# A change to a kernel

A Trainium2 kernel in Tile. Each change is traced through the code before it is run; then its result is given, and at the end why.

## The inputs

From the reference program:

~~~python
D_MODEL = 1024
BATCH = 1
SEQ = 256
DEPTH = 2
N_MIXERS = 2
ROPE_THETA = 500000.0
ROT_DIM = 16
Q_BLOCK = 128
NORM_EPS = 1e-6
NEG_INF = -1e30
DA_HEAD_DIM = 64
DA_V_DIM = 2 * DA_HEAD_DIM
DA_HEADS = D_MODEL // DA_V_DIM
NSA_HEAD_DIM = 64
NSA_HEADS = D_MODEL // NSA_HEAD_DIM
NSA_KV_GROUPS = 2
NSA_HEADS_PER_GROUP = NSA_HEADS // NSA_KV_GROUPS
NSA_CMP_BLOCK = 32
NSA_CMP_STRIDE = 16
NSA_CMP_HIDDEN = 4 * NSA_HEAD_DIM
NSA_SEL_BLOCK = 64
NSA_TOP_N = 16
NSA_WINDOW = 512
NSA_FORCE = 1e4
NSA_IN_DIM = NSA_HEADS * NSA_HEAD_DIM + 6 * NSA_KV_GROUPS * NSA_HEAD_DIM + 3 * NSA_HEADS
MOE_GROUPS = 4
MOE_EXPERTS_PER_GROUP = 8
MOE_EXPERTS = MOE_GROUPS * MOE_EXPERTS_PER_GROUP
MOE_TOP_K = 2
MOE_HIDDEN = D_MODEL // 4
HEAD_DIM = 64
D_MIX = D_MODEL
GROUP_W = D_MIX // 4
N_HEADS_A = GROUP_W // HEAD_DIM
N_HEADS_B = GROUP_W // HEAD_DIM
N_GROUPS_C = 4
N_GROUPS_D = 4
MOBA_BLOCK = 256
MOBA_TOPK = 3
QBLOCK = 128
ROPE_DIM = HEAD_DIM // 4
SGU_CHUNK = 128
D_FF = 2816
def setup_inputs(seed=0):
    out = dict(first_inputs(seed))
    for name, value in second_inputs(seed + 1).items():
        if name != "x":
            out[name + "_2"] = value
    return out
def setup_inputs(seed=0):
    import zlib
    import numpy as np
    out = dict(_drawn_inputs(seed))
    spreads = {}
    factors = {'diff_lambda': 7.032,
     'diff_subln_g': 4.088,
     'nsa_cmp_pos': 27.484,
     'nsa_cmp_b1': 31.457,
     'moe_b_group': 22.791,
     'moe_b_expert': 22.981,
     'b_forget_2': 64.0,
     'sgu_ln_g_2': 8.0,
     'sgu_ln_b_2': 31.315,
     'sgu_b_2': 3.593,
     'conv_b_2': 6.704,
     'pool_scale_2': 3.676}
    for name, (base, spread) in spreads.items():
        noise = np.random.default_rng([zlib.crc32(name.encode()), seed]).standard_normal(out[name].shape)
        drawn = base * np.exp(spread * noise) if base else spread * noise
        out[name] = __import__('jax').numpy.asarray(drawn.astype(out[name].dtype))
    for name, factor in factors.items():
        out[name] = (out[name] * factor).astype(out[name].dtype)
    return out
~~~

## The kernel

This version passes the check below. Parts that the changes do not touch are left out, as marked.

~~~python
import math
from contextlib import ExitStack
import numpy as np
import concourse.bass as bass
import concourse.tile as tile
from concourse import mybir
F32 = mybir.dt.float32
F32R = mybir.dt.float32r
BF16 = mybir.dt.bfloat16
I32 = mybir.dt.int32
U32 = mybir.dt.uint32
AF = mybir.ActivationFunctionType
OP = mybir.AluOpType
AX = mybir.AxisListType
PSUM = bass.MemoryType.PSUM
S = 256
D = 1024
KT = D // 128
# ... lines 19 to 24 left out
NE = 32
# ... lines 26 to 47 left out
NS = 4
ND = NE - NS
# ... lines 50 to 56 left out
STATIC = [_pair(ND, ND + 1), _pair(ND + 2, ND + 3)]
# ... lines 58 to 65 left out
def shape_constants():
# ... lines 67 to 97 left out
    for g, win in enumerate(POOL_WINDOWS):
# ... lines 99 to 105 left out
def emit(tc, A, out, dbg=None):
# ... lines 107 to 109 left out
    with ctx:
        cons = ctx.enter_context(tc.tile_pool(name="cons", bufs=1))
        wp = ctx.enter_context(tc.tile_pool(name="wp", bufs=RING))
        sp = ctx.enter_context(tc.tile_pool(name="sp", bufs=2))
        hp = ctx.enter_context(tc.tile_pool(name="hp", bufs=8))
        tp = ctx.enter_context(tc.tile_pool(name="tp", bufs=2))
        ps = ctx.enter_context(tc.tile_pool(name="ps", bufs=4, space=PSUM))
        def con(shape, name, dt=F32):
            return cons.tile(shape, dt, name=name, tag=name)
        def heap(shape, name, dt=F32):
            return hp.tile(shape, dt, name=name, tag="heap")
        def tmp(shape, name, dt=F32, bufs=None):
            n = int(np.prod(shape[1:])) * (2 if dt == BF16 else 4)
            if n > 1024:
                assert n <= 2048, (name, n)
                return tp.tile(shape, dt, name=name, tag="t2k", bufs=T2)
            if n > 384:
                return tp.tile(shape, dt, name=name, tag="t1k", bufs=T1)
            return tp.tile(shape, dt, name=name, tag=name, bufs=bufs or 2)
        def bank(shape, name, tag="ps", dt=F32):
            return ps.tile(shape, dt, name=name, tag=tag, bufs=4)
# ... lines 131 to 133 left out
        mm = nc.tensor.matmul
        def copy(o, i, eng=0):
            if eng == 0:
                act(o, i, AF.Copy)
            else:
                dve.tensor_copy(o, i)
        vec = heap([128, N_VEC, 128], "vec")
        pool.memset(vec[:, 0, :], 0.0)
        pool.memset(vec[:, 1:, :], 0.0)
        cf = con([128, C_END], "cf")
        nc.sync.dma_start(cf, A["const_f"])
        xn = heap([128, 2, D], "xn")
# ... lines 146 to 169 left out
        ident = cf[:, C_ID:C_ID + 128]
        identb = con([128, 128], "identb", BF16)
        dve.tensor_copy(identb, ident)
        negb = con([128, 128], "negb", BF16)
        dve.tensor_copy(negb, cf[:, C_NEG:C_NEG + 128])
        uinc = cf[:, C_UINC:C_UINC + 128]
        ustrb = con([128, 128], "ustrb", BF16)
        dve.tensor_sub(ustrb, uinc, ident)
        onesb = con([128, 128], "onesb", BF16)
        dve.memset(onesb, 1.0)
        ones = con([128, 128], "ones")
        dve.memset(ones, 1.0)
        b32 = con([128, 64], "b32", BF16)
        dve.memset(b32, 32.0)
        keyb = con([1, 96], "keyb", BF16)
        dve.tensor_copy(keyb, cf[0:1, C_KR:C_KR + 96])
        mean1 = con([128, 128], "mean1")
        dve.memset(mean1, 1.0 / D)
        mean2 = con([128, 1], "mean2")
        dve.memset(mean2, 1.0 / 128)
        epsc = con([128, 2], "epsc")
        dve.memset(epsc[:, 0:1], EPS)
        dve.memset(epsc[:, 1:2], LN_EPS)
        vecT = con([128, N_VEC * 128], "vecT")
        def vector_columns(t):
            p = bank([128, 128], "pvec")
            nc.tensor.transpose(p, vec[:, t, :], ident)
# ... lines 197 to 200 left out
        XT = con([128, KT, S], "XT")
        for k2 in range(KT // 2):
            p = bank([128, 2, S], "pxt")
            for kk in range(2):
                for b in range(2):
                    k = 2 * k2 + kk
                    nc.tensor.transpose(p[:, kk, b * 128:(b + 1) * 128], xn[:, b, k * 128:(k + 1) * 128], ident)
            copy(XT[:, 2 * k2:2 * k2 + 2, :], p, k2 % 2)
# ... lines 209 to 212 left out
        def split(w, shape):
# ... lines 214 to 216 left out
            for i in range(NSPLIT):
                s = slice(i * n, i * n + n)
                act(hi[:, s, :], w[:, s, :], AF.Copy)
                dve.tensor_sub(lo[:, s, :], w[:, s, :], hi[:, s, :])
            return hi, lo
        def hilo(src, shape, name):
            hi = heap(shape, name + "h", F32R)
            lo = heap(shape, name + "l", F32R)
# ... lines 225 to 231 left out
        def proj_nat(hh, hl, W, groups, evac, fill=None):
            for c0, n in groups:
                pt = []
                for half in range(2):
                    w = wload(kp(W[512 * half:512 * half + 512, c0:c0 + n]), [128, 4, n])
                    wh, wl = split(w, [128, 4, n])
                    for b in range(2):
                        if half == 0:
                            pt.append(bank([128, n], "pn", "acc"))
                        for kk in range(4):
                            k = 4 * half + kk
                            t = slice(b * 128, b * 128 + 128)
                            mm3(pt[b], hh[:, k, t], hl[:, k, t], wh[:, kk, :], wl[:, kk, :],
# ... lines 245 to 249 left out
        def proj_T(hh, hl, chunk, evac, fill=None, korder=tuple(range(KT)), post=None):
            for j in range(4):
# ... lines 252 to 254 left out
                for k in korder:
                    for m in range(2):
                        c = slice(m * 128, m * 128 + 128)
# ... lines 258 to 267 left out
        modT = [con([128, 6, KT], f"modT{i}") for i in range(DEPTH)]
        cR = con([128, KT, 32], "cR")
        def cond():
            ca = tmp([128, KT], "ca")
            act(ca, VC("c", 0, KT), AF.Silu)
            dve.tensor_copy(cR, ca[:, :, None].to_broadcast([128, KT, 32]))
        def ada(i, v):
            box = []
            def step(c):
                w = wload(kp(A["ada_w"][i][256 * c:256 * c + 256, v * D:v * D + D]), [128, 2, D])
                if c == 0:
                    box.append(bank([128, 256], "pada"))
                p = box[0]
                for kk in range(2):
                    k = 2 * c + kk
                    for j in range(4):
                        mm(p[32 * j:32 * j + 32, :], cR[:, k, :], w[:, kk, 256 * j:256 * j + 256], start=(k == 0),
# ... lines 285 to 287 left out
                row = tmp([128, 256], "adarow")
                act(row, p, AF.Copy)
                p2 = bank([128, 2, 128], "padaT")
                for h in range(2):
                    nc.tensor.transpose(p2[:, h, :], row[:, h * 128:(h + 1) * 128], ident)
                o = modT[i][:, v, :].rearrange("p (i h) -> p i h", h=2)
                src = p2.rearrange("p h (i q) -> p i h q", q=32)[:, :, :, 0]
                bias = VC(f"ada_b{i}", v * KT, KT).rearrange("p (i h) -> p i h", h=2)
                dve.tensor_add(o, src, bias)
            return [lambda c=c: step(c) for c in range(4)]
        def preload(func, after):
            d = tmp([128, 1], "preload")
            act(d, after, func, scale=0.0, bias=epsc[:, 0:1])
        def sum_squares(p, sq, src, k2, start):
            act(sq[:, 2 * k2:2 * k2 + 2, :], src[:, 2 * k2:2 * k2 + 2, :], AF.Square)
            for k in (2 * k2, 2 * k2 + 1):
                for b in range(2):
                    mm(p[:, b:b + 1], sq[:, k, 128 * b:128 * b + 128], mean1[:, 0:1],
                       start=(start and k == 0 and b == 0), stop=(k == KT - 1), skip_group_check=True)
        def rstd_cols(p, eps_col):
            sd = tmp([128, 2], "sd")
            act(sd, p, AF.Sqrt, bias=epsc[:, eps_col:eps_col + 1])
            rt = tmp([128, 2], "rt")
            dve.reciprocal(rt, sd)
            return rt
        def rstd_of(src, eps_col):
            sq = heap([128, KT, S], "sq")
            p = bank([128, 2], "pss")
            for k2 in range(KT // 2):
                sum_squares(p, sq, src, k2, True)
            rt = rstd_cols(p, eps_col)
            r = bank([128, S], "prs")
            for b in range(2):
                nc.tensor.transpose(r[:, b * 128:(b + 1) * 128], rt[:, b:b + 1].to_broadcast([128, 128]), ident)
            return r
        def affine(o, x, scale, bias, on_dve):
            if on_dve:
                dve.tensor_scalar(o, x, scale, bias, op0=OP.mult, op1=OP.add)
            else:
                act(o, x, AF.Identity, scale=scale, bias=bias)
        def mod_scale(i, which):
            a = tmp([128, KT], "nscale")
            dve.scalar_tensor_tensor(a, modT[i][:, 3 * which + 1, :], 1.0, VC("norm_g", (2 * i + which) * KT, KT),
                                     op0=OP.add, op1=OP.mult)
            return a
        def mod_norm(i):
            a = mod_scale(i, 0)
            sh = modT[i][:, 0, :]
            r = rstd_of(XT, 0)
            h = heap([128, KT, S], "h")
            hh, hl = hilo(None, [128, KT, S], "h")
            for k in range(KT):
                dve.scalar_tensor_tensor(h[:, k, :], XT[:, k, :], a[:, k:k + 1], r, op0=OP.mult, op1=OP.mult)
                act(hh[:, k, :], h[:, k, :], AF.Identity, bias=sh[:, k:k + 1])
                dve.scalar_tensor_tensor(hl[:, k, :], h[:, k, :], sh[:, k:k + 1], hh[:, k, :], op0=OP.add,
                                         op1=OP.subtract)
            return hh, hl
        def add_gated(gate):
            def evac(m, p):
                dve.scalar_tensor_tensor(XT[:, m, :], p, gate[:, m:m + 1], XT[:, m, :], op0=OP.mult, op1=OP.add)
            return evac
        def rope(v, heads, cos2, sin2, eng):
            t1 = tmp([128, 8, 16], "rot1")[:, :heads, :]
            t2 = tmp([128, 8, 16], "rot2")[:, :heads, :]
            eng.tensor_mul(t2[:, :, 0:8], v[:, :, 8:16], sin2[:, None, 0:8].to_broadcast([128, heads, 8]))
            eng.tensor_mul(t2[:, :, 8:16], v[:, :, 0:8], sin2[:, None, 8:16].to_broadcast([128, heads, 8]))
            eng.tensor_mul(t1, v[:, :, 0:16], cos2[:, None, :].to_broadcast([128, heads, 16]))
            eng.tensor_add(v[:, :, 0:16], t1, t2)
        cs1 = con([128, 2, 2, 16], "cs1")
        def rope_tables():
# ... lines 358 to 362 left out
            for b in range(2):
                dve.tensor_scalar(ang[:, b, :], cf[:, C_INVF:C_INVF + 8], pf[:, b:b + 1], None, op0=OP.mult)
            n = tmp([128, 2, 8], "angn")
            dve.tensor_scalar(n, ang, 1.0 / (2 * math.pi), MAGIC, op0=OP.mult, op1=OP.add)
# ... lines 367 to 369 left out
            c3 = math.floor((2 * math.pi - c1 - c2) * 2 ** 27) / 2 ** 27
            c4 = 2 * math.pi - c1 - c2 - c3
            for c in (c1, c2, c3, c4):
                dve.scalar_tensor_tensor(ang, n, -c, ang, op0=OP.mult, op1=OP.add)
# ... lines 374 to 376 left out
            dve.tensor_scalar(q[:, :, 0, :], ang, math.pi / 2, None, op0=OP.add)
            w = tmp([128, 2, 8], "angw")
            dve.tensor_scalar(w, q[:, :, 0, :], math.pi, -2 * math.pi, op0=OP.is_gt, op1=OP.mult)
# ... lines 380 to 385 left out
            dve.tensor_scalar(cs1[:, :, 1, 0:8], sc[:, :, 1, :], -1.0, None, op0=OP.mult)
            dve.tensor_copy(cs1[:, :, 1, 8:16], sc[:, :, 1, :])
        def scores(qT, kz, tag):
            s1 = bank([128, 2, 256], "s1", tag)
            mm(s1, qT[:, 128:256], kz, start=True, stop=False, skip_group_check=True)
            s0 = bank([128, 2, 128], "s0", tag)
# ... lines 392 to 435 left out
        def diff_attention(hh, hl, gate, fill, before_out):
# ... lines 437 to 469 left out
            def head_scores(h):
                s0, s1 = scores(qT[:, h, :], kz[h // 4][:, h % 4, :, :], "acc")
# ... lines 472 to 480 left out
            def head_out(h, pp):
# ... lines 482 to 488 left out
                sq = tmp([128, S], "dsq")
# ... lines 490 to 522 left out
        def nsa_attention(hh, hl, gate, fill, before_out):
# ... lines 524 to 526 left out
            KZ = heap([128, 2, 2, S], "nkz")
            pool.memset(KZ, 0.0)
            XK = heap([128, 2, 1024], "ncx")
            X = XK[:, 0].rearrange("p (j m c) -> p j m c", j=2, m=16)
# ... lines 531 to 558 left out
            for j in range(2):
# ... lines 560 to 564 left out
                for g in range(2):
                    for half in range(2):
                        rows = slice(64 * half, 64 * half + 64)
# ... lines 568 to 586 left out
            pc = bank([128, 2, 2, 2, 32], "pchT")
# ... lines 588 to 656 left out
            def head_scores(h, g):
                s0, s1 = scores(qT[:, h, :], KZ[:, g], "acc")
# ... lines 659 to 719 left out
        def slots(tag, n):
            return [{"w": wp, "whi": sp, "wlo": sp, "heap": hp}[tag].tile([128, 2048], F32, name="ew", tag=tag)
                    for _ in range(n)]
# ... lines 723 to 733 left out
        def router(i):
# ... lines 735 to 743 left out
            as2 = tmp([128, 2, 8], "as2", bufs=1)
# ... lines 745 to 748 left out
            for k in range(KT):
                mm(pb, sh[:, k:k + 1].to_broadcast([128, 128]), wr[i][:, k, :], start=(k == 0), stop=(k == KT - 1))
# ... lines 751 to 753 left out
            def take(k2):
                if not box:
                    box.extend([bank([128, 2, LG + 1], "plg"), heap([128, KT, S], "sq")])
                pl, sq = box
                for k in (2 * k2, 2 * k2 + 1):
                    for b in range(2):
                        mm(pl[:, b, 0:LG], XT[:, k, 128 * b:128 * b + 128], wra[:, k, :], start=(k == 0 and b == 0),
                           stop=(k == KT - 1), skip_group_check=True)
                sum_squares(pl[:, :, LG], sq, XT, k2, False)
            return as2, lgb, box, take
        def moe(i, gate, prepared):
            as2, lgb, (pl, _), _ = prepared
# ... lines 766 to 768 left out
            for b in range(2):
                dve.scalar_tensor_tensor(lg[:, b, :], pl[:, b, 0:LG], rt[:, b:b + 1], lgb, op0=OP.mult, op1=OP.add)
            hn = [heap([128, 2, D], f"hn{s}", F32R) for s in "hl"]
            xs = heap([128, 2, D], "xs")
            for b in range(2):
                for c in range(2):
                    p = bank([128, 512], "phn")
                    for q in range(4):
                        nc.tensor.transpose(p[:, q * 128:(q + 1) * 128], XT[:, 4 * c + q, b * 128:(b + 1) * 128], ident)
                    pv = p.rearrange("t (p k) -> t k p", k=KT)
                    hv, lv, xv = (x[:, b, :].rearrange("t (k p) -> t k p", k=KT)[:, :, 64 * c:64 * c + 64]
                                  for x in (*hn, xs))
                    act(xv, pv, AF.Copy, scale=rt[:, b:b + 1])
                    act(hv, xv, AF.Copy)
                    pool.tensor_sub(lv, xv, hv)
            iota = cf[:, C_IOTA:C_IOTA + 256]
            gv, gf = top8(lg[:, :, 0:8], "tg")
            other = tmp([128, 2, 4], "other", bufs=1)
            for b in range(2):
                dve.tensor_scalar(other[:, b, :], iota[:, 0:4], gf[:, b, 0:1], -3e38, op0=OP.not_equal, op1=OP.mult)
            le = tmp([128, 2, 32], "le", bufs=1)
            b4 = [128, 2, 4, 8]
            dve.tensor_add(le.rearrange("p b (g e) -> p b g e", e=8),
                           lg[:, :, 8:LG].rearrange("p b (g e) -> p b g e", e=8),
                           other[:, :, :, None].to_broadcast(b4))
            ev_, ef = top8(le, "te")
            o1 = tmp([128, 2, 32], "o1", bufs=1)
            memb = tmp([128, 2, 2, 32], "memb", BF16, bufs=1)
            for b in range(2):
                dve.tensor_scalar(o1[:, b, :], iota[:, 0:32], ef[:, b, 0:1], None, op0=OP.is_equal)
            for c in range(2):
                for b in range(2):
                    dve.scalar_tensor_tensor(memb[:, b, c, :], iota[:, 0:32], ef[:, b, 1:2], o1[:, b, :],
                                             op0=OP.is_equal, op1=OP.add)
            pq = bank([64, 40], "pcnt")
            for b in range(2):
                mm(pq[:, 0:32], b32, memb[:, b, 0, :], start=(b == 0), stop=False, skip_group_check=True)
            mm(pq[:, 0:32], onesb[0:1, 0:64], keyb[:, 0:32], start=False, stop=True, skip_group_check=True)
            for b in range(2):
                mm(pq[:, 32:33], memb[:, b].rearrange("p c e -> p (c e)"), b32[:, 0:1], start=False, stop=False,
                   skip_group_check=True)
            mm(pq[:, 32:33], keyb[:, 32:96], onesb[0:1, 0:1], start=False, stop=True, skip_group_check=True)
            for b in range(2):
                mm(pq[:, 33:34], memb[:, b].rearrange("p c e -> p (c e)"), onesb[:, 0:1], start=False, stop=(b == 1),
# ... lines 813 to 818 left out
            dve.tensor_reduce(erank, krow, axis=AX.X, op=OP.add)
            Q2 = tmp([64, 64], "Q2", bufs=1)
            dve.tensor_scalar(Q2, cf[0:64, C_IB:C_IB + 64], erank, None, op0=OP.is_equal)
# ... lines 822 to 825 left out
            dve.tensor_copy(ids, pid)
            short = tmp([1, 32], "short", bufs=1)
            dve.tensor_sub(short, pid[:, 1, :], cf[0:1, C_CAP:C_CAP + 32])
            over = tmp([1, 4], "over", bufs=1)
            for c, (lo, hi) in enumerate([(0, NE)] + REST_RANKS):
                dve.tensor_reduce(over[:, c:c + 1], short[:, lo:hi], axis=AX.X, op=OP.max)
# ... lines 832 to 837 stand in the diff
            pt = tmp([128, 2], "ptop", bufs=1)
            dve.tensor_reduce(pt, eg[:, :, 0:4], axis=AX.X, op=OP.add)
            dve.reciprocal(pt, pt)
            e2 = tmp([128, 2], "e2", bufs=1)
            dve.tensor_sub(e2, ev_[:, :, 1], ev_[:, :, 0])
            act(e2, e2, AF.Exp)
            den = tmp([128, 2], "den", bufs=1)
            dve.tensor_scalar(den, e2, 1.0, None, op0=OP.add)
            dve.reciprocal(den, den)
# ... lines 847 to 859 stand in the diff
                dve.tensor_scalar(o1[:, b, :], o1[:, b, :], wt[:, 0, b:b + 1], None, op0=OP.mult)
                dve.scalar_tensor_tensor(rc[:, b, 1, :], o2[:, b, :], wt[:, 1, b:b + 1], o1[:, b, :], op0=OP.mult,
                                         op1=OP.add)
            prT = bank([64, 2, 128], "prcT")
            for b in range(2):
                nc.tensor.transpose(prT[:, b, :], rc[:, b].rearrange("p c e -> p (c e)"), ident)
            rcT = tmp([64, 2, 128], "rcT")
            act(rcT, prT, AF.Copy)
# ... lines 868 to 871 left out
            rk = tmp([128, 2, 32], "rk", bufs=1)
            dve.tensor_copy(rk, prs[:, :, 0, :])
            c3 = tmp([128, 2, 32, 3], "c3", BF16, bufs=1)
            rem = tmp([128, 2, 32], "rem", bufs=1)
            dve.tensor_copy(rem, prs[:, :, 1, :])
            for c in range(3):
                dve.tensor_copy(c3[:, :, :, c], rem)
                if c < 2:
                    dve.tensor_sub(rem, rem, c3[:, :, :, c])
            acc = [bank([128, 2, S], "acc", "acc") for _ in range(4)]
            started = [False]
            def reg(c, r, engine):
# ... lines 884 to 935 stand in the diff
                if (nm, r) in statics:
                    return statics[nm, r]
                if slot[0] == 0:
                    new = slots("whi", 2) + slots("wlo", 2)
                    both = new + ring
                    js = [j % len(both) for j in range(3 * NE - len(statics) - TAIL)]
# ... lines 942 to 946 left out
                if r >= ND:
                    return eload(w, nm, i, slice(r - ND, r - ND + 1), nc.sync)
                kw = {"cond": reg(1, r, SP) > 0} if r >= COND else {}
                return eload(w, nm, i, bass.ds(reg(0, r, SP), 1), nc.sync, **kw)
            def experts(blocks):
                return list(dict.fromkeys(b[2] for b in blocks))
            def glu(P, p):
                blocks, hg, PT, cws = P
                sg = tmp([128, 256], "sg")
                act(sg, p[:, 0, :], AF.Silu)
                a = tmp([128, 2, 128], "aa")
                dve.scalar_tensor_tensor(a.rearrange("r f p -> r p f"), sg.rearrange("r (p f) -> r p f", f=2), cws,
                                         p[:, 1, :].rearrange("r (p f) -> r p f", f=2), op0=OP.mult, op1=OP.mult)
                return blocks, a, PT
            def up(P):
                blocks, hg = P[:2]
                p = bank([128, 2, 256], "pgu")
                if covered(blocks) < 128:
                    dve.memset(p, 0.0)
                w = [{r: load(nm, r) for r in experts(blocks)} for nm in ("gate", "up")]
                for g in range(2):
                    for k in range(KT):
                        for row, M, r, s0 in blocks:
                            mm(p[row:row + M, g, :], hg[:, k, row:row + M], w[g][r][:, k, :],
                               start=(g == 0 and k == 0), stop=(k == KT - 1), skip_group_check=True)
                return glu(P, p)
            def scatter(p, dh, PT, last):
                yh = tmp([128, 512], "yh", F32R)
                yl = tmp([128, 512], "yl", F32R)
                act(yh, p, AF.Copy)
                dve.tensor_sub(yl, p, yh)
                for mq in range(4):
                    m = 4 * dh + mq
                    c = slice(128 * mq, 128 * mq + 128)
                    mm(acc[m // 2][:, m % 2, :], yl[:, c], PT, start=(not started[0] and m % 2 == 0), stop=False,
                       skip_group_check=True)
                    mm(acc[m // 2][:, m % 2, :], yh[:, c], PT, start=False, stop=last, skip_group_check=True)
# ... lines 984 to 991 left out
            def down(P, last):
                blocks, a, PT = P
                if last:
                    preload(AF.Sqrt, a[:, 0, 0:1])
                wd = {r: load("down", r) for r in experts(blocks)}
                aT = hidden_T(a)
                for dh in range(2):
                    p = bank([128, 512], "py")
                    if covered(blocks) < 128:
                        dve.memset(p, 0.0)
                    for f in range(2):
                        for row, M, r, s0 in blocks:
                            mm(p[row:row + M, :], aT[:, f, row:row + M], wd[r][:, f, 512 * dh:512 * dh + 512],
# ... lines 1005 to 1015 stand in the diff
                    dve.memset(p, 0.0)
                for g, nm in enumerate(("gate", "up")):
                    for e in experts(blocks):
                        w = rload(nm, e)
                        for row, M, r, s0 in blocks:
                            for k in range(KT if r == e else 0):
                                mm(p[row:row + M, g, :], hg[:, k, row:row + M], w[:, k, :],
                                   start=(g == 0 and k == 0), stop=(k == KT - 1), skip_group_check=True)
                _, a, PT = glu(P, p)
                aT = hidden_T(a)
                py = [bank([128, 512], "py") for _ in range(2)]
                if covered(blocks) < 128:
                    for p in py:
                        dve.memset(p, 0.0)
                for e in experts(blocks):
                    w = rload("down", e)
                    for row, M, r, s0 in blocks:
                        for dh in range(2 if r == e else 0):
                            for f in range(2):
                                mm(py[dh][row:row + M, :], aT[:, f, row:row + M], w[:, f, 512 * dh:512 * dh + 512],
                                   start=(f == 0), stop=(f == 1), skip_group_check=True)
                for dh in range(2):
                    scatter(py[dh], dh, PT, False)
            def flag(c):
# ... lines 1040 to 1046 stand in the diff
            started[0] = True
            with tc.If(flag(0) > 0):
                for c, group in enumerate(REST):
                    with tc.If(flag(c + 1) > 0):
# ... lines 1051 to 1062 stand in the diff
            down(prev, True)
            ev = add_gated(gate)
            for m in range(KT):
                ev(m, acc[m // 2][:, m % 2, :])
        def dump(name):
            if name in dbg:
                nc.sync.dma_start(dbg[name], XT)
        def layer_norm(g, b, last=False):
            mu = bank([128, S], "pmean")
            for k in range(KT):
                mm(mu, mean1, XT[:, k, :], start=(k == 0), stop=(k == KT - 1))
            for k2 in range(KT // 2):
                s = slice(2 * k2, 2 * k2 + 2)
                dve.tensor_sub(XT[:, s, :], XT[:, s, :], mu[:, None, :].to_broadcast([128, 2, S]))
            r = rstd_of(XT, 1)
            hh = hl = None
            if not last:
                hh, hl = hilo(None, [128, KT, S], "f")
            for k2 in range(KT // 2):
                s = slice(2 * k2, 2 * k2 + 2)
                dve.tensor_mul(XT[:, s, :], XT[:, s, :], r[:, None, :].to_broadcast([128, 2, S]))
                for k in (2 * k2, 2 * k2 + 1):
                    affine(XT[:, k, :], XT[:, k, :], g[:, k:k + 1], b[:, k:k + 1], k % 4 == 3)
                if not last:
                    act(hh[:, s, :], XT[:, s, :], AF.Copy)
                    dve.tensor_sub(hl[:, s, :], XT[:, s, :], hh[:, s, :])
            return hh, hl
        def add_scaled(m, p):
            dve.scalar_tensor_tensor(XT[:, m, :], XT[:, m, :], ALPHA, p, op0=OP.mult, op1=OP.add)
# ... lines 1092 to 1094 left out
        def second_small(l):
            bfc, lng, lnb = con([128, 4], "bfc"), con([128, 256], "lng"), con([128, 256], "lnb")
            swT, pwz = con([128, 4, 128], "swT"), con([128, 2, 128], "pwz")
# ... lines 1098 to 1109 left out
            dve.tensor_mul(swT, p, uinc[:, None, :].to_broadcast([128, 4, 128]))
        def mixer(l, hh, hl):
            W = A["w_in_2"][l]
            bfc, lng, lnb, swT, pwz = second[l]
            qk2 = heap([128, 2, 2, 512], "mqk")
            qk, qkb = qk2[:, 0], qk2[:, 1]
            vq = heap([128, 2048], "mvq")
            vz = vq[:, 0:1024].rearrange("p (b c) -> p b c", b=2)
            qT = vq[:, 1024:2048].rearrange("p (j q) -> p j q", j=4)
            fz = heap([128, 2, 772], "mfz")
            kz = heap([128, 4, 2, S], "mkz")
            pool.memset(kz, 0.0)
            band = heap([128, 4, 384], "band")
            nc.sync.dma_start(band, A["const_band"].rearrange("p (g s) -> p g s", g=4))
            yh, yl = hilo(None, [128, KT, S], "y")
            gL = heap([128, 2, 1024], "mgl")
# ... lines 1126 to 1128 left out
            def evac(b, c0, n, p):
                if c0 == 0:
                    act(qk[:, b, 0:256], p[:, 0:256], AF.Copy, scale=0.125)
                    act(qk[:, b, 256:512], p[:, 256:512], AF.Copy)
                    rope(qk[:, b, :].rearrange("p (h d) -> p h d", d=64), 8, cs[:, b, 0, :], cs[:, b, 1, :], pool)
                elif c0 == 512:
                    act(vz[:, b, 0:256], p[:, 0:256], AF.Copy)
                    act(qkb[:, b, 0:256], p[:, 256:512], AF.Copy, scale=0.125)
                elif c0 == 1024:
                    act(qkb[:, b, 256:512], p[:, 0:256], AF.Copy)
                    act(vz[:, b, 256:512], p[:, 256:512], AF.Copy)
                else:
                    act(fz[:, b, c0 - 1536:c0 - 1536 + n], p, AF.Copy)
# ... lines 1142 to 1150 left out
            dve.tensor_add(x, fz[:, :, 0:4], bfc[:, None, :].to_broadcast([128, 2, 4]))
            ax = tmp([128, 2, 4], "lf_a")
            dve.scalar_tensor_tensor(ax, x, -1.0, x, op0=OP.mult, op1=OP.max)
# ... lines 1154 to 1156 left out
            dve.tensor_scalar(u, e, 1.0, None, op0=OP.add)
            lnu = tmp([128, 2, 4], "lf_l")
            act(lnu, u, AF.Ln)
            t = tmp([128, 2, 4], "lf_t")
            dve.tensor_scalar(t, u, -1.0, None, op0=OP.add)
            dve.tensor_sub(t, e, t)
            dve.reciprocal(u, u)
            dve.tensor_mul(t, t, u)
            dve.tensor_add(lnu, lnu, t)
            dve.tensor_scalar(x, x, 0.0, None, op0=OP.min)
            dve.tensor_sub(x, x, lnu)
            pc = bank([128, 2, 4], "pcum")
            mm(pc[:, 0, :], uinc, x[:, 0, :], start=True, stop=True, skip_group_check=True)
            mm(pc[:, 1, :], ones, x[:, 0, :], start=False, stop=False, skip_group_check=True)
            mm(pc[:, 1, :], uinc, x[:, 1, :], start=False, stop=True, skip_group_check=True)
            cc = tmp([128, 2, 2, 8], "lf_c")
            dve.memset(cc, 1.0)
            dve.tensor_copy(cc[:, :, 0, 0:4], pc)
            dve.tensor_scalar(cc[:, :, 1, 4:8], pc, -1.0, None, op0=OP.mult)
            pl = bank([128, 2, S], "plr")
            for side in range(2):
                for b in range(2):
                    nc.tensor.transpose(pl[0:8, side, b * 128:(b + 1) * 128], cc[:, b, side, :], ident)
            R = tmp([128, S], "lf_R", bufs=1)
            pool.memset(L, 0.0)
            pool.memset(R, 0.0)
            for h in range(4):
                dve.tensor_scalar(L[0:8, h, :], pl[0:8, 0, :], cf[0:8, C_LSEL + h:C_LSEL + h + 1], None, op0=OP.mult)
# ... lines 1185 to 1188 left out
            mu = tmp([128, 2, 4], "sg_mu")
            dve.tensor_reduce(mu, v, axis=AX.X, op=OP.add)
            dve.tensor_scalar(mu, mu, 1.0 / 64, None, op0=OP.mult)
            vn = tmp([128, 2, 256], "sg_v", bufs=1)
            vv = vn.rearrange("p b (g c) -> p b g c", c=64)
            pool.tensor_sub(vv, v, mu[:, :, :, None].to_broadcast(b4))
            sq = tmp([128, 2, 4, 64], "sg_sq", bufs=1)
            pool.tensor_mul(sq, vv, vv)
            var = tmp([128, 2, 4], "sg_var")
            dve.tensor_reduce(var, sq, axis=AX.X, op=OP.add)
            act(var, var, AF.Sqrt, scale=1.0 / 64, bias=epsc[:, 1:2])
            dve.reciprocal(var, var)
            pool.tensor_mul(vv, vv, var[:, :, :, None].to_broadcast(b4))
            pool.tensor_mul(vn, vn, lng[:, None, :].to_broadcast([128, 2, 256]))
            pool.tensor_add(vn, vn, lnb[:, None, :].to_broadcast([128, 2, 256]))
# ... lines 1204 to 1209 left out
            for g in range(4):
                dve.scalar_tensor_tensor(yv[:, :, g, :], pm[:, g], VC("sgu_b_2", 4 * l + g), uv[:, :, g, :],
                                         op0=OP.add, op1=OP.mult)
# ... lines 1213 to 1216 left out
            act(yh[:, 4:6, :], pt, AF.Copy)
# ... lines 1218 to 1233 left out
            for j in range(2):
                dve.tensor_scalar(yd[:, j, :], pp2[:, j, :], VC("pool_scale_2", 2 * l + j), None, op0=OP.mult)
            act(yh[:, 6:8, :], yd, AF.Copy)
            dve.tensor_sub(yl[:, 6:8, :], yd, yh[:, 6:8, :])
            def pair_scores(j):
                s0, s1 = scores(qT[:, j, :], kz[:, j, :, :], "ps")
                if j >= 2:
                    for c in range(2):
                        h = 2 * (j - 2) + c
                        mm(s1[:, c, :], L[:, h, 128:256], R, start=False, stop=False, skip_group_check=True)
                        mm(s0[:, c, :], L[:, h, 0:128], R[:, 0:128], start=False, stop=False, skip_group_check=True)
                mask(s0, s1)
                p0, p1, r = softmax(s0, s1)
# ... lines 1247 to 1369 left out
        for k2 in range(KT // 2):
# ... lines 1371 to 1383 left out
        on = heap([128, 2, D], "on")
# ... lines 1385 to 1411 left out
~~~

## The check

Each version is built for the chip and then run in the instruction-level simulator with its race detector on. The run must end, and the outputs must be finite and agree with the reference within bounds. A version can fail by a data race, a semaphore race, a deadlock, NaN or inf, wrong values, a read of memory that it has not written, or a refusal by the build. The simulator fills memory that was never written with NaN and refuses most reads of bytes that still belong to an earlier tile. Tile gives a tile its slot at its first write; tiles of one tag take their slots in the order in which the code first writes them, while other ready work may be reordered; a deadlock over slots is found when the kernel is built.

## Change 1, to the kernel above

~~~diff
--- before.py
+++ after.py
@@ -832,6 +832,64 @@
             overi = tmp([1, 4], "overi", I32, bufs=1)
             dve.tensor_scalar(over, over, 0.0, None, op0=OP.max)
             dve.tensor_copy(overi, over)
+            pr = bank([128, 2, 32], "prank")
+            mm(pr[:, 0, :], ustrb, memb[:, 0, 0, :], start=True, stop=True, skip_group_check=True)
+            mm(pr[:, 1, :], onesb, memb[:, 0, 0, :], start=False, stop=False, skip_group_check=True)
+            mm(pr[:, 1, :], ustrb, memb[:, 1, 0, :], start=False, stop=True, skip_group_check=True)
+            rc = tmp([128, 2, 2, 32], "rc", bufs=1)
+            dve.scalar_tensor_tensor(rc[:, :, 0, :], pr, 1.0, memb[:, :, 0, :], op0=OP.add, op1=OP.mult)
+            dve.tensor_scalar(rc[:, :, 0, :], rc[:, :, 0, :], -1.0, None, op0=OP.add)
+            def covered(blocks):
+                return max(row + M for row, M, _, _ in blocks)
+            def gather(passes, hg=None):
+                n = 128 * len(passes)
+                Pb = tmp([128, 2, 256], "Pb", BF16)
+                for i, blocks in enumerate(passes):
+                    if covered(blocks) < 128:
+                        dve.memset(Pb[:, :, 128 * i + covered(blocks):128 * i + 128], 0.0)
+                    for row, M, r, s0 in blocks:
+                        for b in range(2):
+                            place = rk[:, b, r:r + 1] if r < ND else rc[:, b, 0, r - ND:r - ND + 1]
+                            dve.tensor_scalar(Pb[:, b, 128 * i + row:128 * i + row + M], iota[:, s0:s0 + M], place, None,
+                                              op0=OP.is_equal)
+                Pr = tmp([128, 2, 256], "Pr", F32R)
+                act(Pr[:, :, 0:n], Pb[:, :, 0:n], AF.Copy)
+                if hg is None:
+                    hg = heap([128, KT, 256], "hg")
+                for k2 in range(KT // 2):
+                    p = bank([128, 2, 256], "pg")
+                    for kk in range(2):
+                        k = 2 * k2 + kk
+                        for b in range(2):
+                            for part in range(2):
+                                mm(p[:, kk, 0:n], hn[part][:, b, k * 128:(k + 1) * 128], Pr[:, b, 0:n],
+                                   start=(b == 0 and part == 0), stop=(b == 1 and part == 1), skip_group_check=True)
+                    for kk in range(2):
+                        k = 2 * k2 + kk
+                        affine(hg[:, k, 0:n], p[:, kk, 0:n], as2[:, 0, k:k + 1], as2[:, 1, k:k + 1], kk == 1)
+                return passes, Pb, hg
+            def weights(gathered):
+                passes, Pb, hg = gathered
+                res = []
+                for i, blocks in enumerate(passes):
+                    rows = slice(128 * i, 128 * i + 128)
+                    p = bank([128, 2, 128], "pPT", dt=BF16)
+                    for b in range(2):
+                        nc.tensor.transpose(p[:, b, :], Pb[:, b, rows], identb)
+                    t = tmp([128, S], "PT", F32R)
+                    act(t, p.rearrange("p b s -> p (b s)"), AF.Copy)
+                    p = bank([128, 3], "pcw")
+                    if covered(blocks) < 128:
+                        dve.memset(p, 0.0)
+                    for b in range(2):
+                        for row, M, r, s0 in blocks:
+                            mm(p[row:row + M, :], Pb[:, b, 128 * i + row:128 * i + row + M], c3[:, b, r, :],
+                               start=(b == 0), stop=(b == 1), skip_group_check=True)
+                    cws = tmp([128, 1], "cws", bufs=4)
+                    dve.tensor_reduce(cws, p, axis=AX.X, op=OP.add)
+                    res.append((blocks, hg[:, :, rows], t, cws))
+                return res
+            P = gather(STATIC)
             eg = tmp([128, 2, 8], "eg", bufs=1)
             dve.tensor_sub(eg, lg[:, :, 0:8], gv[:, :, 0:1].to_broadcast([128, 2, 8]))
             act(eg, eg, AF.Exp)
@@ -847,13 +905,6 @@
             wt = tmp([128, 2, 2], "wt", bufs=1)
             dve.tensor_mul(wt[:, 0, :], den, pt)
             dve.tensor_mul(wt[:, 1, :], wt[:, 0, :], e2)
-            pr = bank([128, 2, 32], "prank")
-            mm(pr[:, 0, :], ustrb, memb[:, 0, 0, :], start=True, stop=True, skip_group_check=True)
-            mm(pr[:, 1, :], onesb, memb[:, 0, 0, :], start=False, stop=False, skip_group_check=True)
-            mm(pr[:, 1, :], ustrb, memb[:, 1, 0, :], start=False, stop=True, skip_group_check=True)
-            rc = tmp([128, 2, 2, 32], "rc", bufs=1)
-            dve.scalar_tensor_tensor(rc[:, :, 0, :], pr, 1.0, memb[:, :, 0, :], op0=OP.add, op1=OP.mult)
-            dve.tensor_scalar(rc[:, :, 0, :], rc[:, :, 0, :], -1.0, None, op0=OP.add)
             o2 = tmp([128, 2, 32], "o2", bufs=1)
             dve.tensor_sub(o2, memb[:, :, 0, :], o1)
             for b in range(2):
@@ -884,52 +935,6 @@
                 return nc.values_load(ids[0:1, c, r:r + 1], engines=[engine], min_val=0, max_val=(NE - 1, S)[c],
                                       skip_runtime_bounds_check_because="a place in a permutation of the experts, or a"
                                       " number of tokens")
-            def covered(blocks):
-                return max(row + M for row, M, _, _ in blocks)
-            def prep(passes, hg=None):
-                n = 128 * len(passes)
-                Pb = tmp([128, 2, 256], "Pb", BF16)
-                for i, blocks in enumerate(passes):
-                    if covered(blocks) < 128:
-                        dve.memset(Pb[:, :, 128 * i + covered(blocks):128 * i + 128], 0.0)
-                    for row, M, r, s0 in blocks:
-                        for b in range(2):
-                            dve.tensor_scalar(Pb[:, b, 128 * i + row:128 * i + row + M], iota[:, s0:s0 + M],
-                                              rk[:, b, r:r + 1], None, op0=OP.is_equal)
-                Pr = tmp([128, 2, 256], "Pr", F32R)
-                act(Pr[:, :, 0:n], Pb[:, :, 0:n], AF.Copy)
-                if hg is None:
-                    hg = heap([128, KT, 256], "hg")
-                for k2 in range(KT // 2):
-                    p = bank([128, 2, 256], "pg")
-                    for kk in range(2):
-                        k = 2 * k2 + kk
-                        for b in range(2):
-                            for part in range(2):
-                                mm(p[:, kk, 0:n], hn[part][:, b, k * 128:(k + 1) * 128], Pr[:, b, 0:n],
-                                   start=(b == 0 and part == 0), stop=(b == 1 and part == 1), skip_group_check=True)
-                    for kk in range(2):
-                        k = 2 * k2 + kk
-                        affine(hg[:, k, 0:n], p[:, kk, 0:n], as2[:, 0, k:k + 1], as2[:, 1, k:k + 1], kk == 1)
-                res = []
-                for i, blocks in enumerate(passes):
-                    rows = slice(128 * i, 128 * i + 128)
-                    p = bank([128, 2, 128], "pPT", dt=BF16)
-                    for b in range(2):
-                        nc.tensor.transpose(p[:, b, :], Pb[:, b, rows], identb)
-                    t = tmp([128, S], "PT", F32R)
-                    act(t, p.rearrange("p b s -> p (b s)"), AF.Copy)
-                    p = bank([128, 3], "pcw")
-                    if covered(blocks) < 128:
-                        dve.memset(p, 0.0)
-                    for b in range(2):
-                        for row, M, r, s0 in blocks:
-                            mm(p[row:row + M, :], Pb[:, b, 128 * i + row:128 * i + row + M], c3[:, b, r, :],
-                               start=(b == 0), stop=(b == 1), skip_group_check=True)
-                    cws = tmp([128, 1], "cws", bufs=4)
-                    dve.tensor_reduce(cws, p, axis=AX.X, op=OP.add)
-                    res.append((blocks, hg[:, :, rows], t, cws))
-                return res
             slot = [0]
             ring_order = []
             def load(nm, r):
@@ -1005,11 +1010,10 @@
                                start=(f == 0), stop=(f == 1), skip_group_check=True)
                     scatter(p, dh, PT, last)
             def rest(blocks):
-                P = prep([blocks], rest_hg)[0]
+                P = weights(gather([blocks], rest_hg))[0]
                 hg = P[1]
                 def rload(nm, r):
                     e = slice(r - ND, r - ND + 1) if r >= ND else bass.ds(reg(0, r, mybir.EngineType.Pool), 1)
-                    rest_w.append(rest_w.pop(0))
                     return eload(rest_w[0], nm, i, e, pool)
                 p = bank([128, 2, 256], "pgu")
                 if covered(blocks) < 128:
@@ -1040,7 +1044,7 @@
                 return nc.values_load(overi[0:1, c:c + 1], min_val=0, max_val=S,
                                       skip_runtime_bounds_check_because="a number of tokens")
             rest_hg = heap([128, KT, 256], "hg")
-            rest_w = slots("heap", 2)
+            rest_w = slots("heap", 1)
             for m2 in range(4):
                 mm(acc[m2], identb, ustrb[:, 0:1].to_broadcast([128, 512]), start=True, stop=False,
                    skip_group_check=True)
@@ -1051,12 +1055,13 @@
                         for blocks in group:
                             rest(blocks)
             todo = STATIC + PASSES
-            P = prep(todo[0:2])
+            preload(AF.Silu, epsc[:, 0:1])
+            P = weights(P)
             prev = None
             for j in range(len(todo)):
                 cur = up(P.pop(0))
                 if not P and j + 1 < len(todo):
-                    P = prep(todo[j + 1:j + 3])
+                    P = weights(gather(todo[j + 1:j + 3]))
                 if prev is not None:
                     down(prev, False)
                 prev = cur
~~~

### Trace

**Step 1. The hunks.**
- Hunk 1 moves `pr`/`rc` up. It adds `gather`, which is the first half of `prep` with a new `place`, and `weights`, the second half. It calls `P = gather(STATIC)` before the gate softmax. It touches "ps" banks, t1k (`rc`, `Pb`), t2k (`Pr`) and heap (`hg`).
- Hunk 2 removes `pr`/`rc` from the old place.
- Hunk 3 removes `prep`.
- Hunk 4 makes `rest` use `weights(gather(...))` and drops the rotation of `rest_w`.
- Hunk 5 has `slots("heap", 1)` instead of 2.
- Hunk 6 adds `preload(AF.Silu, ...)`, `P = weights(P)`, and a split call in the loop.

**Step 2. Names at the early call.** `gather(STATIC)` runs before `rk` and `c3` are assigned. Does it touch them? Outside the lines that fill it, `c3` is read only in `weights`, first called in `rest`, after `c3` is filled. `rk[...]` sits in `... if r < ND else rc[...]`. STATIC is `_pair(ND, ND + 1), _pair(ND + 2, ND + 3)`, so r is 28, 29, 30, 31 and only the `rc` arm is evaluated, with columns 0 to 3. `hn`, `iota`, `as2`, `ustrb`, `onesb` and `memb` all have their writes above. `identb` is a constant. The loop variable `i` is local to each helper, so the layer index used by `load` and `rload` is untouched. No printed line between the two assignments rebinds `P`; `glu`, `up`, `down` and `rest` have their own.

**Step 3. Does the new `place` hold the same number?** `rc[:, :, 0, :]` is (count of earlier members + 1) * member - 1: the token's place in expert e, or -1. `rk` is a copy of `prs[:, :, 0, :]`, the same values ordered by rank. For r ≥ ND, `load` fetches `slice(r - ND, r - ND + 1)`, so rank 28 is expert 0 and rank 31 is expert 3. Column `r - ND` of `rc` is therefore the expert whose weights are used. The lines building `prs` are left out, but rank and expert must agree there for `load` to be right. Integers to 256 are exact in fp32, and -1 never equals an iota entry. The scalar is a `[128,1]` fp32 SBUF operand, as `rk` was; VectorE accepts it.

**Step 4. `pr` accumulation.** `pr[:, 0]` has start=True, which clears the bits of the whole bank. `pr[:, 1]` then has start=False and overwrites on clear bits, and the third matmul adds. The Trainium skill's PSUM page gives this idiom for disjoint columns in one bank. The bank is read once by `scalar_tensor_tensor` with one PSUM input, then it is free. `rc` plane 1 is written later by `rc[:, b, 1, :]`, disjoint from plane 0.

**Step 5. PSUM slots.** Tag "ps" has 4 banks. By the early call, `pl` has been read by `lg`, and `pq` and `pid` have their readers above. `gather` takes `pg` four times (k2 = 0, 1, 2, 3), each released by its two affines. `acc` has its own four. Nothing in "ps" stays open from `gather` to `weights`: `pPT` and `pcw` are opened and read inside `weights`.

**Step 6. t1k slots.** `rc` is 128*4 = 512 bytes, so it goes to t1k despite `bufs=1`. `Pb` is 1024 bytes, also t1k. Both now live longer: the static `Pb` until `weights(P)` after the rest section, and `rc` into `rest` if REST contains r ≥ ND, as `rload` allows for. T1 is left out. Can a minimum be drawn from the passing loop? At j = 1 after `up`, still needed are PT0, a0, PT1, a1; then Pb, PT2 and PT3 are first written, with `down(prev)` still to come. That is 7 live at once in the order written, so likely T1 is at least 7. In `rest`: rc, static Pb, own Pb, PT, sg, a is 6. `hidden_T`'s tile comes after sg and own Pb have had their last readers; even counting them, 7. Before that rc, Pb and rcT make 3. The worry likely closes against the loop's own count.

After the rest section the loop starts with static Pb, PT0, PT1, and `rc` gone: the same as before.

**Step 7. Heap slots, bufs=8.** Before the change, the rest section held hnh, hnl, rest_hg and two rest_w: 5. Now it holds hnh, hnl, static hg, rest_hg and one rest_w: 5. Any heap tiles taken in the left-out lines around the ring add equally to both. At the early gather, hnh, hnl and hg are live, and `xs` and `sq` are waiting only on readers already issued (`pool.tensor_sub(lv, xv, hv)`; the sums behind `rt`). No reader of theirs comes after hg. In the loop the static hg and the next hg coexist, as before. `Pr` of 2048 bytes in t2k is read only inside `gather`.

**Step 8. One `rest_w` tile.** First trip: `rload("gate", e)` writes the tile and its matmuls follow for all k. Second: the next expert, or "up", writes the same bytes. Does any view survive the overwrite? `w = rload(nm, e)` is consumed by the loops directly under it, and the down phase does likewise; `aT` and `py` are separate tiles. Last trip: down for the last expert. So each DMA is write-after-read against earlier matmuls of the same tile, which Tile orders with a semaphore. The cost is overlap only. No other printed line indexes `rest_w[1]`.

**Step 9. Data carried over the If.** Static Pb and hg are written before `tc.If(flag(0) > 0)` and read after. `rest` gathers into `rest_hg`, a different tile, and its own Pb takes another slot while static Pb still has readers. With the branch skipped or taken, the static bytes remain. `todo[0:2]` is exactly STATIC (length 2), so `weights(P)` returns two entries; at j = 1 `P` is empty and `todo[2:4]` is gathered, as before.

**Step 10. Unwritten bytes.** `Pb` gets a memset beyond `covered(blocks)` in each half, and `pcw` keeps its memset under the same condition. The static gather has n = 256, so all of hg is written. `preload` computes Silu(0*eps + eps) from `epsc[:, 0:1]`, set by memset at the start; its output has no reader. Its tag "preload" already exists, with no growth.

**Step 11. Weighing.** The riskiest new access is `rc[:, b, 0, r - ND]` replacing `rk`, read before the sort result and possibly again in `rest`. It is closed by `slice(r - ND, r - ND + 1)` in `load` for the mapping, and by the count of 7 for the slot. The longer-lived hg is paid for by `slots("heap", 1)`. The residual risk is in unseen T1 and ring lines. No fault was found, so the forecast is that the version passes.

Verdict before the run: it passes the check (chance of passing: 88 in 100).

### Result

The version deadlocked.

~~~text
DeadlockException: Deadlock detected!
Tile pwz_14066 (needed by I-14067, InstMemset from kernel.py::1104) is waiting for a slot of tag 'pwz' (without tag= or offset=, a tile's tag is its name) of pool 'cons' (bufs=1); all of that tag's slots are held by pwz_1433.
Tile Pb_2097 (needed by I-2088, BassTileConditionalBlock from kernel.py::1052) is waiting for a slot of tag 't1k' of pool 'tp' (bufs=9); only 2 of that tag's slots are held (by Pb_1976, rc_1973), but this control-flow block can't start until as many are free as its body uses.
Tile w_6381 (needed by I-6382, InstDMACopy from kernel.py::211) is waiting for a slot of tag 'w' (without tag= or offset=, a tile's tag is its name) of pool 'wp' (bufs=7); all of that tag's slots are held by ew_1846, ew_1847, ew_1848, ew_1849, ew_1850, ew_1851, ew_1852.
Tile bfc_14062 (needed by I-14068, InstDMACopy from kernel.py::1099) is waiting for a slot of tag 'bfc' (without tag= or offset=, a tile's tag is its name) of pool 'cons' (bufs=1); all of that tag's slots are held by bfc_1429.
Tile lng_14063 (needed by I-14069, InstDMACopy from kernel.py::1099) is waiting for a slot of tag 'lng' (without tag= or offset=, a tile's tag is its name) of pool 'cons' (bufs=1); all of that tag's slots are held by lng_1430.
Tile lnb_14064 (needed by I-14070, InstDMACopy from kernel.py::1099) is waiting for a slot of tag 'lnb' (without tag= or offset=, a tile's tag is its name) of pool 'cons' (bufs=1); all of that tag's slots are held by lnb_1431.
If the tiles on a line above must be live at the same time, raise bufs= for their tag or give some of them another tag.
  line 1413, in kernel: with tile.TileContext(nc) as tc:
~~~

## Trying a fix

The block at line 1052, `with tc.If(flag(0) > 0):`, cannot start: its body needs more 't1k' slots than the seven that `Pb_1976` and `rc_1973` leave of nine. The other lines concern other tags. Step 6 counted live tiles, not the block's reservation. `P = gather(STATIC)` fills `Pb` before the block, but `P = weights(P)`, its last reader, stands behind it, so neither can yield. `rc` is likely kept by `place` inside `rest`, through ranks from ND upward. Previously `prep` built `Pb` after the block and `place` was always `rk`. A repair must hold neither tile across the block. Separate tags would need SBUF of unknown room; calling `weights` earlier would keep two `PT`. So the late `Pb` is rebuilt from `rk`, and only the early gather reads `rc`.

~~~diff
--- before.py
+++ after.py
@@ -842,6 +842,5 @@
             def covered(blocks):
                 return max(row + M for row, M, _, _ in blocks)
-            def gather(passes, hg=None):
-                n = 128 * len(passes)
+            def places(passes, early=False):
                 Pb = tmp([128, 2, 256], "Pb", BF16)
                 for i, blocks in enumerate(passes):
@@ -850,7 +849,11 @@
                     for row, M, r, s0 in blocks:
                         for b in range(2):
-                            place = rk[:, b, r:r + 1] if r < ND else rc[:, b, 0, r - ND:r - ND + 1]
+                            place = rc[:, b, 0, r - ND:r - ND + 1] if early else rk[:, b, r:r + 1]
                             dve.tensor_scalar(Pb[:, b, 128 * i + row:128 * i + row + M], iota[:, s0:s0 + M], place, None,
                                               op0=OP.is_equal)
+                return Pb
+            def gather(passes, hg=None, early=False):
+                n = 128 * len(passes)
+                Pb = places(passes, early)
                 Pr = tmp([128, 2, 256], "Pr", F32R)
                 act(Pr[:, :, 0:n], Pb[:, :, 0:n], AF.Copy)
@@ -890,5 +893,5 @@
                     res.append((blocks, hg[:, :, rows], t, cws))
                 return res
-            P = gather(STATIC)
+            P = gather(STATIC, early=True)
             eg = tmp([128, 2, 8], "eg", bufs=1)
             dve.tensor_sub(eg, lg[:, :, 0:8], gv[:, :, 0:1].to_broadcast([128, 2, 8]))
@@ -1057,5 +1060,5 @@
             todo = STATIC + PASSES
             preload(AF.Silu, epsc[:, 0:1])
-            P = weights(P)
+            P = weights((STATIC, places(STATIC), P[2]))
             prev = None
             for j in range(len(todo)):
~~~

The early `Pb` ends with its gather and `rc` with its transposes, so both named slots are free before the block, as in the passing version. The rebuilt `Pb` is first written after the block's own tiles. No SBUF is added. The static `hg` still crosses the block, but one `rest_w` tile fewer keeps the heap count at five. What remains is a heap or ring shortage hidden behind the first fault, or a rank mapping that differs between `rc` and `rk`. Chance of passing: 84 in 100.

The patched version passed the check.

The run confirms that with neither tile held across the block, the build finishes and the outputs agree; the patched version was not run on a chip. The patch cures the fault and gives up reuse of the static `Pb`, which VectorE now builds twice; the early gather stays. "only the early gather reads `rc`" holds for `place` alone: the `prT` transposes read it too. That `rest` kept `rc` was a guess at left-out lines.

## Why change 1 failed

Slots already held by tiles that the body itself uses aside, the message gives the rule: a control-flow block starts only when as many slots of a tag are free as its body uses, so a tile whose remaining readers all stand behind the block counts against that number from the start. In the kernel before the change, `prep(todo[0:2])` stood after the block, and `rc` had its last printed readers in the `prT` transposes before it. Whether freeing only one of the two tiles would suffice was not run, so "A repair must hold neither tile across the block" says more than the message and the run show.

On a chip. The build stops while the instructions are being ordered, so no program exists and nothing reaches a chip.

The trace in hindsight. Step 6 went wrong. It saw that static `Pb` and `rc` live longer, then closed with "T1 is at least 7" against the most tiles live at one moment in `rest`. That took the body to fetch and return slots one by one while outer tiles keep theirs.

The printed code gave reason to doubt it. Each `rest` first-writes `Pb`, `PT`, `sg` and `aa` in t1k, and `over` has four columns, one for `(0, NE)` and so likely three for groups. That makes likely at least 12 such tiles, enough to rotate through all 9 slots, so a tile held across the block was the thing to question.

Step 9 checked the bytes of the carried tiles and said that the body's own `Pb` "takes another slot", but did not ask whether the block can start while static `Pb` holds one. Step 11 rested on the count of 7. Step 3 held: the patched version gathers by `rc`, scatters by `rk`, and its values agree.

To carry over. When a change makes a tile of a rotating tag live across a control-flow block such as `tc.If`, makes the body read one written before it, or gives the body more tiles of that tag, compare the tag's bufs less the tiles held only for readers behind the block with the slots the whole body uses, not with the peak number live inside it.
